# A change to a kernel

A Trainium2 kernel in Tile for eight cores. Each change is traced through the code before it is run; then its result is given, and at the end why.

## The inputs

From the reference program:

~~~python
D_MODEL = 1024
BATCH = 1
SEQ = 2048
DEPTH = 1
N_META = 16
D_MIX = D_MODEL
GLA_HEADS = 4
GLA_DK = D_MIX // 4 // GLA_HEADS
GLA_DV = D_MIX // 2 // GLA_HEADS
GLA_RANK = 16
GLA_TAU = 16.0
GLA_CHUNK = 64
GLA_PAD = GLA_CHUNK - N_META
SWA_HEADS = 8
SWA_KV_HEADS = 2
SWA_GROUP = SWA_HEADS // SWA_KV_HEADS
SWA_HD = D_MIX // 2 // SWA_HEADS
SWA_WINDOW = 128
SWA_BLOCK = 128
ROPE_DIM = SWA_HD // 4
ROPE_THETA = 500000.0
D_FF = 4 * D_MODEL
EPS = 1e-5
IN_SIZES = (GLA_HEADS * GLA_DK,
            GLA_HEADS * GLA_DK,
            GLA_HEADS * GLA_DV,
            GLA_HEADS * GLA_DV,
            GLA_RANK,
            SWA_HEADS * SWA_HD,
            SWA_KV_HEADS * SWA_HD,
            SWA_KV_HEADS * SWA_HD)
D_IN = sum(IN_SIZES)
kernel_name = "hybrid_gla_swa_sink_meta_layer"
_drawn_inputs = setup_float32
def setup_float32(seed: int = 0) -> dict:
    key = jax.random.key(0)
    ks = jax.random.split(key, 14)
    f32 = jnp.float32
    nrm = lambda k, shape, s: jax.random.normal(k, shape, f32) * s
    return {
        "x": nrm(ks[0], (BATCH, SEQ, D_MODEL), 1.0),
        "meta_tokens": nrm(ks[1], (N_META, D_MODEL), 1.0),
        "norm_mix_w": 1.0 + nrm(ks[2], (DEPTH, D_MODEL), 0.02),
        "w_in": nrm(ks[3], (DEPTH, D_MODEL, D_IN), D_MODEL ** -0.5),
        "w_gate_up": nrm(ks[4], (DEPTH, GLA_RANK, GLA_HEADS * GLA_DK), GLA_RANK ** -0.5),
        "b_gate": nrm(ks[5], (DEPTH, GLA_HEADS * GLA_DK), 0.1),
        "gla_norm_w": 1.0 + nrm(ks[6], (DEPTH, GLA_DV), 0.02),
        "sinks": nrm(ks[7], (DEPTH, SWA_HEADS), 1.0),
        "w_out": nrm(ks[8], (DEPTH, D_MIX, D_MODEL), D_MIX ** -0.5),
        "norm_ff_w": 1.0 + nrm(ks[9], (DEPTH, D_MODEL), 0.02),
        "w_ff1": nrm(ks[10], (DEPTH, D_MODEL, D_FF), D_MODEL ** -0.5),
        "w_ff2": nrm(ks[11], (DEPTH, D_FF, D_MODEL), D_FF ** -0.5),
        "final_norm_w": 1.0 + nrm(ks[12], (D_MODEL,), 0.02),
    }
def setup_float32(seed=0):
    import zlib
    import numpy as np
    out = dict(_drawn_inputs(seed))
    spreads = {}
    factors = {'norm_mix_w': 3.112,
     'b_gate': 2.82,
     'gla_norm_w': 6.356,
     'sinks': 64.0,
     'norm_ff_w': 10.108,
     'final_norm_w': 8.265}
    for name, (base, spread) in spreads.items():
        noise = np.random.default_rng([zlib.crc32(name.encode()), seed]).standard_normal(out[name].shape)
        drawn = base * np.exp(spread * noise) if base else spread * noise
        out[name] = __import__('jax').numpy.asarray(drawn.astype(out[name].dtype))
    for name, factor in factors.items():
        out[name] = (out[name] * factor).astype(out[name].dtype)
    return out
def setup_inputs():
    return {k: jnp.asarray(v).astype(jnp.bfloat16) for k, v in setup_float32(0).items()}
~~~

## The kernel

This version passes the check below.

~~~python
import numpy as np
import ml_dtypes
import concourse.bass as bass
import concourse.tile as tile
from concourse import mybir
from concourse.libnrt import PhysicalAddress, get_dma_mask_from_physical, logical_to_physical_core_id
F32 = mybir.dt.float32
BF = mybir.dt.bfloat16
U16 = mybir.dt.uint16
ACT = mybir.ActivationFunctionType
ALU = mybir.AluOpType
AX = mybir.AxisListType
EPS = 1e-5
NEG = -1e30
GROUPS = [list(range(8))]
def input_shard_spec():
    return {}
def _consts():
    P = 128
    ar = np.arange(P)
    ident = np.eye(P)
    rot = np.zeros((P, P))
    for h in range(2):
        for d in range(8):
            rot[h * 64 + d + 8, h * 64 + d] = -1.0
            rot[h * 64 + d, h * 64 + d + 8] = 1.0
    swap = np.roll(np.eye(P), 64, axis=1)
    rep = np.zeros((P, P))
    for h in range(8):
        for j in range(16):
            rep[j, h * 16 + j] = 1.0
    cmt = (ar[:, None] <= ar[None, :]).astype(float)
    tril = cmt.T.copy()
    vmm = np.zeros((P, 8))
    for h in range(8):
        vmm[h * 16:(h + 1) * 16, h] = 1.0
    parts = dict(cmt=cmt, rot=rot, swap=swap, rep=rep, tril=tril, vmm=vmm)
    offs, o = {}, 0
    for k, v in parts.items():
        offs[k] = (o, o + v.shape[1])
        o += v.shape[1]
    shared = np.concatenate(list(parts.values()), axis=1).astype(ml_dtypes.bfloat16)
    inv = 1.0 / (500000.0 ** (np.arange(0, 16, 2, dtype=np.float64) / 16))
    rope = np.zeros((8, P, 800))
    aux = np.zeros((8, P, 84), np.float32)
    for c in range(8):
        pos = np.concatenate([16 + 256 * c - 128 + np.arange(384), np.arange(16)]).astype(np.float64)
        ang = inv[:, None] * pos[None, :]
        cos = np.ones((64, 400))
        sin = np.zeros((64, 400))
        cos[:8] = cos[8:16] = np.cos(ang)
        sin[:8] = sin[8:16] = np.sin(ang)
        rope[c] = np.concatenate([np.tile(cos, (2, 1)), np.tile(sin, (2, 1))], axis=1)
        w = np.zeros((8, 8))
        for s in range(8):
            for t in range(s + 1, c):
                w[s, t] = 1.0
        w[7, :c] = 1.0
        msk = np.zeros(8)
        msk[:c] = 1.0
        msk[7] = 1.0
        aux[c, :, :64] = w.reshape(-1)
        aux[c, :, 72:80] = msk
        aux[c, :, 81] = NEG if c == 0 else 0.0
    return offs, ident.astype(ml_dtypes.bfloat16), shared, rope.astype(ml_dtypes.bfloat16), aux
def kernel(tc: tile.TileContext, ins: dict, outs: list) -> None:
    nc = tc.nc
    out = outs[0]
    offs, ident_np, shared_np, rope_np, aux_np = _consts()
    ident_d = nc.inline_tensor(ident_np, name="ident_tab")
    shared_d = nc.inline_tensor(shared_np, name="shared_tab")
    rope_d = nc.inline_tensor(rope_np, name="rope_tab")
    aux_d = nc.inline_tensor(aux_np, name="aux_tab")
    NSH = shared_np.shape[1]
    x2 = ins["x"][0]
    w_in = ins["w_in"][0].rearrange("(k p) c -> p k c", p=128)
    w_out = ins["w_out"][0].rearrange("(k p) c -> p k c", p=128)
    w1 = ins["w_ff1"][0].rearrange("(k p) c -> p k c", p=128)
    w2 = ins["w_ff2"][0].rearrange("(k p) c -> p k c", p=128)
    nc.scalar.preload_act_table_set("natural_log_exp_and_others")
    pid = nc.sync.partition_id()
    from contextlib import ExitStack
    with ExitStack() as es:
        cp = es.enter_context(tc.tile_pool(name="cp", bufs=1))
        wk = es.enter_context(tc.tile_pool(name="wk", bufs=2))
        ps = es.enter_context(tc.tile_pool(name="ps", bufs=4, space=bass.MemoryType.PSUM))
        php = es.enter_context(tc.tile_pool(name="ph", bufs=1))
        wp = es.enter_context(tc.tile_pool(name="wp", bufs=1))
        dr = es.enter_context(tc.tile_pool(name="dr", bufs=1, space=bass.MemoryType.DRAM))
        def T(shape, dt=BF, name="t"):
            return cp.tile(shape, dt, name=name)
        def PH(off, shape, dt=BF, name="ph"):
            return php.tile(shape, dt, name=name, offset=off)
        tags = dict(xn=("a2k", 3), fn=("a2k", 3), pts=("a2k", 3), sige=("a2k", 3), sq=("b2k", 2), hsq=("b2k", 2), ptc=("b2k", 2))
        tags["at"] = ("at", 2)
        for n_ in ("og", "qraw", "qt1", "qt2", "oswa", "kt1", "gsq"):
            tags[n_] = ("c1k", 4)
        def W(shape, dt=BF, name="w", bufs=2):
            tag, bufs = tags.get(name, (name, bufs))
            return wk.tile(shape, dt, name=name, tag=tag, bufs=bufs)
        nb = dict(acc=2, tr=2, f=2, o=2)
        def PA(shape=(128, 512), dt=F32, name="pa", tag="acc"):
            return ps.tile(list(shape), dt, name=name, tag=tag, bufs=nb[tag])
        def PT(shape, dt=BF, name="pt", tag="tr"):
            return ps.tile(list(shape), dt, name=name, tag=tag, bufs=nb[tag])
        def PO(shape=(128, 512), dt=F32, name="po"):
            return ps.tile(list(shape), dt, name=name, tag="o", bufs=2)
        V, S, PE, G = nc.vector, nc.scalar, nc.tensor, nc.gpsimd
        wz = T([128, 512], name="wz")
        V.memset(wz[:], 0.0)
        warm = PA(tag="o")
        for _ in range(13):
            PE.matmul(warm[:], lhsT=wz[:, 0:128], rhs=wz[:], start=True, stop=True)
        xo = T([128, 2, 1024], name="xo")
        xhm = PH(24576, [128, 2, 1024], name="xhm")
        for b in range(2):
            nc.sync.dma_start(out=xo[:, b, :], in_=x2[bass.ds(pid * 256 + b * 128, 128), :])
        nc.scalar.dma_start(out=xhm[0:16, 1, :], in_=ins["meta_tokens"][:, :])
        ident = T([128, 128], name="ident")
        nc.scalar.dma_start(out=ident[:], in_=ident_d[:, :])
        vec = T([32, 128], name="vec")
        vec2 = T([32, 128], name="vec2")
        wgu = T([128, 256], name="wgu")
        V.memset(vec[:], 0.0)
        V.memset(vec2[:], 0.0)
        V.memset(wgu[:], 0.0)
        nc.scalar.dma_start(out=vec[0:8, :], in_=ins["norm_mix_w"][0].rearrange("(k p) -> k p", p=128))
        nc.scalar.dma_start(out=vec[8:10, :], in_=ins["b_gate"][0].rearrange("(k p) -> k p", p=128))
        nc.scalar.dma_start(out=wgu[0:16, :], in_=ins["w_gate_up"][0])
        nc.gpsimd.dma_start(out=vec2[0:8, :], in_=ins["norm_ff_w"][0].rearrange("(k p) -> k p", p=128))
        nc.gpsimd.dma_start(out=vec2[8:9, :], in_=ins["gla_norm_w"][:, :])
        sh = T([128, NSH], name="sh")
        def C(k):
            a, b = offs[k]
            return sh[:, a:b]
        wg = {}
        sizes = dict(b=(1536, 2064), a=(0, 512), d=(512, 1024), c=(2064, 2320), e=(1024, 1536))
        held = []
        o = 0
        woff = {}
        for k, (lo, hi) in sizes.items():
            woff[k] = o
            o += 8 * (hi - lo) * 2
        hpid = (pid * 256 + 1920) % 2048
        rope = T([128, 800], name="rope")
        aux = T([128, 84], F32, name="aux")
        for k, (lo, hi) in sizes.items():
            wg[k] = wp.tile([128, 8, hi - lo], BF, name="win_" + k, offset=woff[k])
        snk = T([128, 8], name="snk")
        def load_w(k, a, b):
            return nc.sync.dma_start(out=wg[k][:, :, a:b], in_=w_in[:, :, sizes[k][0] + a:sizes[k][0] + b])
        load_w("b", 0, 128)
        load_w("a", 256, 512)
        nc.sync.dma_start(out=xhm[:, 0, :], in_=x2[bass.ds(hpid, 128), :])
        load_w("d", 0, 512)
        load_w("b", 128, 528)
        nc.sync.dma_start(out=aux[:], in_=aux_d[bass.ds(pid, 1)].rearrange("o p f -> (o p) f"))
        load_w("c", 0, 256)
        nc.sync.dma_start(out=rope[:], in_=rope_d[bass.ds(pid, 1)].rearrange("o p f -> (o p) f"))
        nc.sync.dma_start(out=sh[:], in_=shared_d[:, :])
        load_w("a", 0, 256)
        nc.sync.dma_start(out=snk[:], in_=ins["sinks"][0].partition_broadcast(128))
        held.append(load_w("e", 0, 512).ins)
        wo = wp.tile([128, 8, 1024], BF, name="wo", offset=69888)
        for i in range(2):
            d = nc.sync.dma_start(out=wo[:, :, i * 512:(i + 1) * 512], in_=w_out[:, :, i * 512:(i + 1) * 512])
            held.append(d.ins)
        fnw = T([128, 1024], name="fnw")
        w1t = []
        for i in range(8):
            t = wp.tile([128, 8, 512], BF, name=f"w1_{i}", offset=37120 + i * 8192 if i < 4 else (i - 4) * 8192)
            d = nc.sync.dma_start(out=t[:], in_=w1[:, :, i * 512:(i + 1) * 512])
            w1t.append(t)
            held.append(d.ins)
        held.append(nc.sync.dma_start(out=fnw[:], in_=ins["final_norm_w"][:].partition_broadcast(128)).ins)
        w2off = [86272, 90368, 32768] + [69888 + j * 4096 for j in range(4)] + [37120 + j * 4096 for j in range(8)] + [0]
        w2t = []
        for i in range(16):
            t = wp.tile([128, 2, 1024], BF, name=f"w2_{i}", offset=w2off[i])
            d = nc.sync.dma_start(out=t[:], in_=w2[:, 2 * i:2 * i + 2, :])
            held.append(d.ins)
            w2t.append(t)
        d0 = T([128, 2, 272], name="d0")
        G.memset(d0[:], 1.0)
        for c0 in (0, 128, 256):
            G.memset(d0[:, :, c0:c0 + 1], 0.0)
        bdm = T([128, 256], name="bdm")
        G.memset(bdm[:], 0.0)
        G.memset(bdm[0:64, 0:128], 1.0)
        G.memset(bdm[64:128, 128:256], 1.0)
        epst = T([128, 1], F32, name="epst")
        V.memset(epst[:], EPS)
        onet = T([128, 1], F32, name="onet")
        V.memset(onet[:], 1.0)
        vecT = [T([128, 32], F32, name=f"vecT{i}") for i in range(2)]
        nwc, bg = vecT[0][:, 0:8], vecT[0][:, 8:10]
        nfc, gnc = vecT[1][:, 0:8], vecT[1][:, 8:9]
        def cols():
            pv_ = PT([128, 2, 32])
            for i, v in enumerate((vec, vec2)):
                PE.transpose(pv_[:, i], v[:], ident[0:32, 0:32])
            for i in range(2):
                V.tensor_copy(out=vecT[i][:], in_=pv_[:, i])
            yield
        def keep_warm():
            while True:
                for _ in range(4):
                    PE.matmul(warm[:, 0:256], lhsT=wz[:, 0:128], rhs=wz[:, 0:256], start=True, stop=True)
                yield
        def rstd_of(ms, n, name, rows=128):
            l = W([128, n], F32, name=name + "l", bufs=4 if name == "rx" else 2)
            S.activation(out=l[0:rows], in_=ms, func=ACT.Ln, bias=epst[0:rows])
            r = W([128, n], F32, name=name + "r", bufs=4 if name == "rx" else 2)
            S.activation(out=r[0:rows], in_=l[0:rows], func=ACT.Exp, scale=-0.5)
            return r
        def transposed(dst, src, rows, col, tgs):
            cut = 5
            pt = [PT([128, cut, rows], tag=tgs[0]), PT([128, 8 - cut, rows], tag=tgs[1])]
            for k in range(8):
                PE.transpose(pt[k >= cut][:, k % cut, :], src[0:rows, k * 128:(k + 1) * 128], ident[0:rows, 0:rows])
            yield
            V.tensor_tensor(out=dst[:, 0:cut], in0=pt[0][:], in1=col[:, 0:cut, None].to_broadcast([128, cut, rows]), op=ALU.mult)
            for k in range(cut, 8):
                S.activation(out=dst[:, k], in_=pt[1][:, k - cut, :], func=ACT.Copy, scale=col[:, k:k + 1])
        uT = PH(0, [128, 8, 512], name="uT")
        G.memset(uT[:, :, 400:512], 0.0)
        def load_norm(s):
            rows = 16 if s == 3 else 128
            sq = W([128, 1024], BF, name="sq", bufs=2)
            ss = W([128, 1], F32, name="ss", bufs=4)
            xs = (xhm[:, 0], xo[:, 0], xo[:, 1], xhm[0:16, 1])[s]
            if s in (1, 3):
                S.activation(out=sq[0:rows], in_=xs, func=ACT.Square, scale=1 / 32, accum_out=ss[0:rows])
            else:
                V.scalar_tensor_tensor(out=sq[:], in0=xs, scalar=1 / 1024, in1=xs, op0=ALU.mult, op1=ALU.mult, accum_out=ss[:])
            yield
            r = rstd_of(ss[0:rows], 1, "rx", rows)
            yield
            xn = W([128, 1024], BF, name="xn")
            V.tensor_scalar(out=xn[0:rows], in0=xs, scalar1=r[0:rows], scalar2=None, op0=ALU.mult)
            dst = uT[:, :, s * 128:s * 128 + rows]
            yield from transposed(dst, xn, rows, nwc, (("f", "tr"), ("acc", "tr"), ("o", "f"), ("acc", "tr"))[s])
        def projT(w, c0, lo, hi, dst):
            for k in range(8):
                PE.matmul(dst, lhsT=w[:, k, c0:c0 + 128], rhs=uT[:, k, lo:hi], start=(k == 0), stop=(k == 7))
        def projN(w, c0, n, slot, dst):
            for k in range(8):
                PE.matmul(dst, lhsT=uT[:, k, slot * 128:(slot + 1) * 128], rhs=w[:, k, c0:c0 + n], start=(k == 0), stop=(k == 7))
        s16 = 1.0 / 16.0
        glr = T([128, 272], name="glr")
        zmin = PH(8192, [128, 2, 272], F32, name="zmin")
        zabs = PH(10368, [128, 2, 272], F32, name="zabs")
        B = T([128, 2, 272], F32, name="B")
        def gates_task():
            pl = PA([128, 272])
            projT(wg["b"], 0, 128, 400, pl[:])
            S.copy(out=glr[:], in_=pl[:])
            yield
            pz = [PA([128, 272], tag=("f", "o")[p]) for p in range(2)]
            for p in range(2):
                PE.matmul(pz[p][:], lhsT=wgu[:, p * 128:(p + 1) * 128], rhs=glr[:], start=True, stop=True)
                S.activation(out=zabs[:, p, :], in_=pz[p][:], func=ACT.Abs, bias=bg[:, p:p + 1])
            S.activation(out=zabs[:], in_=zabs[:], func=ACT.Exp, scale=-1.0)
            S.activation(out=zabs[:], in_=zabs[:], func=ACT.Ln, bias=onet[:])
            for p in range(2):
                V.tensor_scalar(out=zmin[:, p, :], in0=pz[p][:], scalar1=bg[:, p:p + 1], scalar2=0.0, op0=ALU.add, op1=ALU.min)
            yield
            V.tensor_tensor(out=zmin[:], in0=zmin[:], in1=zabs[:], op=ALU.subtract)
            V.tensor_tensor_scan(out=B[:].rearrange("p a b -> p (a b)"), data0=d0[:].rearrange("p a b -> p (a b)"), data1=zmin[:].rearrange("p a b -> p (a b)"), initial=0.0, op0=ALU.mult, op1=ALU.add)
        Bo = B[:, :, 0:256]
        B4 = Bo.rearrange("p a (g c) -> p a g c", c=64)
        B2 = Bo.rearrange("p a (g c) -> p a g c", c=128)
        kT = T([128, 2, 272], name="kT")
        vt = T([128, 3, 512], name="vt")
        def gk_task():
            for p in range(2):
                pk = PA([128, 272], tag=("acc", "f")[p])
                projT(wg["a"], 256 + p * 128, 128, 400, pk[:])
                yield
                V.tensor_copy(out=kT[:, p, :], in_=pk[:])
                yield
        def gv_task():
            for i, slot in enumerate((1, 2, 3)):
                pv = PA(tag=("o", "acc", "f")[i])
                projN(wg["d"], 0, 512, slot, pv[:])
                yield
                (V.tensor_copy if i == 1 else S.copy)(out=vt[:, i, :], in_=pv[:])
                yield
        cos, sin = rope[:, 0:400], rope[:, 400:800]
        kd = PH(34912, [128, 2, 384], name="kd")
        G.memset(kd[:, :, 272:384], 0.0)
        kbd = T([128, 2, 2, 400], name="kbd")
        G.memset(kbd[:], 0.0)
        qbd = PH(32864, [128, 2, 4, 2, 64], name="qbd")
        G.memset(qbd[:], 0.0)
        bend = T([128, 2, 3], F32, name="bend")
        Ed = PH(20992, [128, 2, 272], BF, name="Ed")
        ebl = T([128, 2, 2], F32, name="ebl")
        kdn = T([128, 6, 128], name="kdn")
        pay = T([128, 260], name="pay")
        S0c = T([128, 2, 256], name="S0c")
        Sm = T([128, 2, 128], name="Sm")
        gath = PH(28672, [128, 8, 260], name="gath")
        def states():
            V.tensor_scalar(out=bend[:, :, 0:2], in0=B2[:, :, :, 127], scalar1=s16, scalar2=None, op0=ALU.mult)
            V.tensor_scalar(out=bend[:, :, 2:3], in0=B[:, :, 271:272], scalar1=s16, scalar2=None, op0=ALU.mult)
            for p in range(2):
                for i, (lo, hi) in enumerate(((0, 128), (128, 256), (256, 272))):
                    S.activation(out=Ed[:, p, lo:hi], in_=B[:, p, lo:hi], func=ACT.Exp, scale=-s16, bias=bend[:, p, i:i + 1])
            S.activation(out=ebl[:], in_=bend[:, :, 0:2], func=ACT.Exp)
            yield
            ptk = PT([128, 6, 128])
            for p in range(2):
                V.tensor_tensor(out=kd[:, p, 0:272], in0=kT[:, p, :], in1=Ed[:, p, :], op=ALU.mult)
                for i in range(3):
                    PE.transpose(ptk[:, p * 3 + i, :], kd[:, p, i * 128:(i + 1) * 128], ident[:])
            yield
            gt32 = W([128, 2], F32, name="gt32")
            V.tensor_tensor(out=gt32[:], in0=B2[:, :, 0, 127], in1=B2[:, :, 1, 127], op=ALU.add)
            V.tensor_copy(out=pay[:, 256:258], in_=gt32[:])
            V.tensor_tensor(out=pay[:, 258:260], in0=gt32[:], in1=pay[:, 256:258], op=ALU.subtract)
            V.tensor_copy(out=kdn[:, 0:3], in_=ptk[:, 0:3])
            S.copy(out=kdn[:, 3:6], in_=ptk[:, 3:6])
            yield
            pS = [PA(), PA()]
            for i in (0, 1):
                for p in range(2):
                    PE.matmul(pS[i][:, p * 256:(p + 1) * 256], lhsT=kdn[:, p * 3 + i, :], rhs=vt[:, i, p * 256:(p + 1) * 256], start=True, stop=True)
            yield
            V.tensor_tensor(out=S0c[:], in0=pS[0][:].rearrange("p (a c) -> p a c", a=2), in1=bdm[:, None, :].to_broadcast([128, 2, 256]), op=ALU.mult)
            for h in range(2):
                r0, r1 = h * 64, h * 64 + 64
                for p in range(2):
                    last = V.scalar_tensor_tensor(
                        out=pay[r0:r1, p * 128:(p + 1) * 128],
                        in0=S0c[r0:r1, p, h * 128:(h + 1) * 128],
                        scalar=ebl[r0:r1, p, 1:2],
                        in1=pS[1][r0:r1, p * 256 + h * 128:p * 256 + (h + 1) * 128],
                        op0=ALU.mult,
                        op1=ALU.add,
                    )
            for d in held:
                tc.add_manual_dep(d, last.ins.name, mybir.DependencyInfo(mybir.DependencyClass.Sync, mybir.DependencyReason.DATA), reason="exchange first")
            yield
            with tc.collective(replica_groups=GROUPS, shared_outs=[gath[:]], sems=1) as cc:
                (recv,) = cc.sems
                inc = cc.remote_dma_broadcast_einops(gath[:], pay[:], remote_sem=recv, repeat="R p f -> S p R f")
                cc.wait_inc(recv, inc, acquire=[gath[:]])
            pm_ = PA()
            for p in range(2):
                PE.matmul(pm_[:, p * 256:(p + 1) * 256], lhsT=kdn[:, p * 3 + 2, :], rhs=vt[:, 2, p * 256:(p + 1) * 256], start=True, stop=True)
            for h in range(2):
                r0, r1 = h * 64, h * 64 + 64
                S.copy(out=Sm[r0:r1], in_=pm_[r0:r1, :].rearrange("p (a c) -> p a c", a=2)[:, :, h * 128:(h + 1) * 128])
        kraw = T([128, 400], name="kraw")
        kr = T([128, 400], name="kr")
        sv = T([128, 4, 128], name="sv")
        dv = T([128, 2, 128], name="dv")
        def swa_k():
            pk = PA([128, 400], tag="f")
            projT(wg["c"], 0, 0, 400, pk[:])
            S.copy(out=kraw[:], in_=pk[:])
            G.tensor_tensor(out=kr[:], in0=kraw[:], in1=cos, op=ALU.mult)
            yield
            prk = PA([128, 400], tag="f")
            PE.matmul(prk[:], lhsT=C("rot"), rhs=kraw[:], start=True, stop=True)
            t1 = W([128, 400], BF, name="kt1", bufs=1)
            V.tensor_tensor(out=t1[:], in0=prk[:], in1=sin, op=ALU.mult)
            V.tensor_tensor(out=kr[:], in0=kr[:], in1=t1[:], op=ALU.add)
            yield
            psw = PA([128, 400], tag="f")
            PE.matmul(psw[:], lhsT=C("swap"), rhs=kr[:], start=True, stop=True)
            for g in range(2):
                G.tensor_copy(out=kbd[g * 64:g * 64 + 64, g, g, :], in_=kr[g * 64:g * 64 + 64, :])
            S.copy(out=kbd[64:128, 0, 1, :], in_=psw[64:128, :])
            V.tensor_copy(out=kbd[0:64, 1, 0, :], in_=psw[0:64, :])
        def swa_v():
            pv = PA([128, 4, 128], tag="o")
            for s_ in range(4):
                projN(wg["c"], 128, 128, s_, pv[:, s_, :])
                if s_ == 1:
                    yield
            yield
            S.copy(out=sv[:], in_=pv[:])
            G.tensor_tensor(out=dv[:], in0=sv[:, 1:3, :], in1=sv[:, 0:2, :], op=ALU.subtract)
        qT = T([128, 2, 2, 128], name="qT")
        qr = T([128, 2, 4, 128], name="qr")
        def q_task(b):
            lo, hi = 128 + b * 128, 256 + b * 128
            pq = PA([128, 4, 128], tag=("f", "o")[b])
            for i in range(4):
                projT(wg["b"], 16 + i * 128, lo, hi, pq[:, i, :])
                if i == 1:
                    yield
            qraw = W([128, 4, 128], BF, name="qraw")
            S.activation(out=qraw[:], in_=pq[:], func=ACT.Copy, scale=0.125)
            yield
            pq2 = PA([128, 2, 128], tag="o")
            for p in range(2):
                projT(wg["a"], p * 128, lo, hi, pq2[:, p, :])
            yield
            S.activation(out=qT[:, b], in_=pq2[:], func=ACT.Copy, scale=0.125)
            yield
            prq = PA([128, 4, 128], tag=("f", "o")[b])
            PE.matmul(prq[:], lhsT=C("rot"), rhs=qraw[:], start=True, stop=True)
            t2 = W([128, 4, 128], BF, name="qt2")
            G.tensor_tensor(out=t2[:], in0=qraw[:], in1=cos[:, None, lo:hi].to_broadcast([128, 4, 128]), op=ALU.mult)
            yield
            t1 = W([128, 4, 128], BF, name="qt1")
            V.tensor_tensor(out=t1[:], in0=prq[:], in1=sin[:, None, lo:hi].to_broadcast([128, 4, 128]), op=ALU.mult)
            V.tensor_tensor(out=qr[:, b], in0=t1[:], in1=t2[:], op=ALU.add)
        vbd = T([128, 8, 64], name="vbd")
        def meta_v():
            vmm = C("vmm")
            pvm = PA([128, 128], tag="f")
            PE.matmul(pvm[:], lhsT=C("rep"), rhs=sv[:, 3, :], start=True, stop=True)
            for g in range(2):
                V.tensor_tensor(
                    out=vbd[:, g * 4:(g + 1) * 4, :],
                    in0=pvm[:, None, g * 64:(g + 1) * 64].to_broadcast([128, 4, 64]),
                    in1=vmm[:, g * 4:(g + 1) * 4, None].to_broadcast([128, 4, 64]),
                    op=ALU.mult,
                )
            yield
        Dm = PH(14720, [128, 2, 4, 64], F32, name="Dm")
        Eq = PH(18944, [128, 2, 4, 64], BF, name="Eq")
        Ek = PH(19968, [128, 2, 4, 64], BF, name="Ek")
        Eb = PH(22080, [128, 2, 256], BF, name="Eb")
        kk = T([128, 2, 2, 2, 64], name="kk")
        kk1 = T([128, 2, 2, 128], name="kk1")
        q2 = T([128, 2, 256], name="q2")
        cmt = C("cmt")
        ats = [None, None]
        def decays():
            V.tensor_tensor(out=Dm[:], in0=B4, in1=B4[:, :, :, 31:32].to_broadcast([128, 2, 4, 64]), op=ALU.subtract)
            cmd = W([128, 2, 2], F32, name="cmd")
            B22 = Bo.rearrange("p a (g i c) -> p a g i c", i=2, c=64)
            V.tensor_tensor(out=cmd[:], in0=B22[:, :, :, 1, 31], in1=B22[:, :, :, 0, 31], op=ALU.subtract)
            yield
            cm = T([128, 2, 2], F32, name="cm")
            S.activation(out=cm[:], in_=cmd[:], func=ACT.Exp, scale=s16)
            S.activation(out=Ek[:], in_=Dm[:], func=ACT.Exp, scale=-s16)
            S.activation(out=Eq[:], in_=Dm[:], func=ACT.Exp, scale=s16)
            S.activation(out=Eb[:], in_=Bo, func=ACT.Exp, scale=s16)
            yield
            kT4 = kT[:, :, 0:256].rearrange("p a (g c) -> p a g c", c=64)
            V.tensor_tensor(out=kk[:].rearrange("p a b h c -> p a (b h) c"), in0=kT4, in1=Ek[:], op=ALU.mult)
            for p in range(2):
                V.tensor_tensor(out=kk1[:, p, :, 0:64], in0=kk[:, p, :, 0, :], in1=cm[:, p, :, None].to_broadcast([128, 2, 64]), op=ALU.mult)
                G.tensor_copy(out=kk1[:, p, :, 64:128], in_=kk[:, p, :, 1, :])
        def intra(b):
            qTb = qT[:, b].rearrange("p a (g c) -> p a g c", c=64)
            for h in range(2):
                r0, r1 = h * 64, h * 64 + 64
                V.tensor_tensor(out=qbd[r0:r1, :, 2 * b:2 * b + 2, h, :], in0=qTb[r0:r1], in1=Eq[r0:r1, :, 2 * b:2 * b + 2], op=ALU.mult)
            V.tensor_tensor(out=q2[:, :, b * 128:(b + 1) * 128], in0=qT[:, b], in1=Eb[:, :, b * 128:(b + 1) * 128], op=ALU.mult)
            yield
            pa = PA([128, 4, 128], tag="o")
            for p in range(2):
                for i in range(2):
                    lhs = kk[:, p, b, :, :].rearrange("p h c -> p (h c)") if i == 0 else kk1[:, p, b, :]
                    PE.matmul(pa[:, 2 * p:2 * p + 2, i * 64:(i + 1) * 64], lhsT=lhs, rhs=qbd[:, p, b * 2 + i, :, :], start=True, stop=True)
            yield
            at = W([128, 4, 128], BF, name="at")
            ats[b] = at
            V.tensor_tensor(out=at[:], in0=pa[:], in1=cmt[:, None, :].to_broadcast([128, 4, 128]), op=ALU.mult)
        gates = [None, None]
        def out_gate(b):
            pr = PA(tag="f")
            projN(wg["e"], 0, 512, 1 + b, pr[:])
            yield
            e = W([128, 512], F32, name="sige")
            V.tensor_scalar(out=e[:], in0=pr[:], scalar1=-40.0, scalar2=None, op0=ALU.max)
            yield
            t = PH(24576 + b * 2048, [128, 512], F32, name=f"sigt{b}")
            S.activation(out=t[:], in_=e[:], func=ACT.Exp, scale=-1.0)
            S.activation(out=t[:], in_=t[:], func=ACT.Ln, bias=onet[:])
            S.activation(out=t[:], in_=t[:], func=ACT.Exp, scale=-1.0)
            gates[b] = gt = T([128, 4, 128], name=f"gate{b}")
            G.tensor_tensor(out=gt[:].rearrange("p h c -> p (h c)"), in0=e[:], in1=t[:], op=ALU.mult)
        tril = C("tril").bitcast(U16)
        oT = [T([128, 8, 128], name=f"oT{b}") for b in range(2)]
        def swa(b):
            den = W([128, 8], F32, name="den")
            ds = W([128, 8], F32, name="ds")
            pr = W([128, 8, 144], BF, name="prob")
            pts = W([128, 8, 128], BF, name="pts")
            ptc = W([128, 8, 128], BF, name="ptc")
            sc, pc, nm, ptp = [None] * 2, [None] * 2, [None] * 2, [None] * 2
            def scores(g):
                sc[g] = W([128, 4, 144], F32, name="sc", bufs=3)
                pm = PT([128, 4, 16], F32)
                pp = PA([128, 4, 128], tag="acc")
                pc[g] = PA([128, 4, 128], tag="acc")
                for i in range(2):
                    p = 2 * g + i
                    lq = qr[:, b, p, :]
                    PE.matmul(pp[:, 2 * i:2 * i + 2, :], lhsT=lq, rhs=kbd[:, g, :, b * 128:(b + 1) * 128], start=True, stop=True)
                    PE.matmul(pc[g][:, 2 * i:2 * i + 2, :], lhsT=lq, rhs=kbd[:, g, :, (b + 1) * 128:(b + 2) * 128], start=True, stop=True)
                    PE.matmul(pm[:, 2 * i:2 * i + 2, :], lhsT=lq, rhs=kbd[:, g, :, 384:400], start=True, stop=True)
                S.activation(out=sc[g][:, :, 0:128], in_=pp[:], func=ACT.Identity, bias=aux[:, 81 + b:82 + b])
                S.copy(out=sc[g][:, :, 128:144], in_=pm[:])
            def maxes(g):
                hs = slice(4 * g, 4 * g + 4)
                V.copy_predicated(out=sc[g][:, :, 0:128], mask=tril[:, None, :].to_broadcast([128, 4, 128]), data=pc[g][:])
                mx = W([128, 4], F32, name="mx")
                V.tensor_reduce(out=mx[:], in_=sc[g][:], axis=AX.X, op=ALU.max)
                V.tensor_tensor(out=mx[:], in0=mx[:], in1=snk[:, hs], op=ALU.max)
                nm[g] = W([128, 4], F32, name="nm")
                V.tensor_scalar(out=nm[g][:], in0=mx[:], scalar1=-1.0, scalar2=None, op0=ALU.mult)
                V.tensor_tensor(out=ds[:, hs], in0=snk[:, hs], in1=mx[:], op=ALU.subtract)
            def exps(g):
                ptp[g] = PT([128, 4, 128])
                for h in range(4):
                    S.activation(out=pr[:, 4 * g + h, :], in_=sc[g][:, h, :], func=ACT.Exp, bias=nm[g][:, h:h + 1], accum_out=den[:, 4 * g + h:4 * g + h + 1])
                    PE.transpose(ptp[g][:, h, :], pr[:, 4 * g + h, 0:128], ident[:])
            def probsT(g):
                hs = slice(4 * g, 4 * g + 4)
                S.copy(out=pts[:, hs], in_=ptp[g][:])
                V.tensor_tensor(out=ptc[:, hs], in0=ptp[g][:], in1=cmt[:, None, :].to_broadcast([128, 4, 128]), op=ALU.mult)
            scores(0)
            yield
            maxes(0)
            yield
            scores(1)
            yield
            maxes(1)
            yield
            exps(0)
            yield
            exps(1)
            prm = W([128, 8, 16], BF, name="prm")
            G.tensor_copy(out=prm[:], in_=pr[:, :, 128:144])
            S.activation(out=ds[:], in_=ds[:], func=ACT.Exp)
            yield
            probsT(0)
            yield
            probsT(1)
            V.tensor_tensor(out=den[:], in0=den[:], in1=ds[:], op=ALU.add)
            V.reciprocal(out=den[:], in_=den[:])
            ptm = PT([128, 128])
            PE.transpose(ptm[:], prm[:].rearrange("p h c -> p (h c)"), ident[:])
            pms = W([128, 128], BF, name="pms")
            S.copy(out=pms[:], in_=ptm[:])
            yield
            pov = PA([128, 8, 64])
            for h in range(8):
                g = h // 4
                PE.matmul(pov[:, h, :], lhsT=pts[:, h, :], rhs=sv[:, b, g * 64:(g + 1) * 64], start=(h == 0), stop=False, skip_group_check=True)
                PE.matmul(pov[:, h, :], lhsT=ptc[:, h, :], rhs=dv[:, b, g * 64:(g + 1) * 64], start=False, stop=False, skip_group_check=True)
            PE.matmul(pov[:], lhsT=pms[:], rhs=vbd[:], start=False, stop=True, skip_group_check=True)
            yield
            os_ = W([128, 8, 64], BF, name="oswa")
            V.tensor_tensor(out=os_[:], in0=pov[:], in1=den[:, :, None].to_broadcast([128, 8, 64]), op=ALU.mult)
            pto = PT([128, 4, 128])
            of = os_[:].rearrange("p h c -> p (h c)")
            for i in range(4):
                PE.transpose(pto[:, i, :], of[:, i * 128:(i + 1) * 128], ident[:])
            S.copy(out=oT[b][:, 4:8, :], in_=pto[:])
        Sin = T([128, 2, 256], name="Sin")
        Sb1 = T([128, 2, 256], name="Sb1")
        def incoming():
            Gs = W([128, 8, 2], F32, name="Gs")
            V.tensor_tensor(out=Gs[:], in0=gath[:, :, 256:258], in1=gath[:, :, 258:260], op=ALU.add)
            pw = W([128, 2, 8, 8], F32, name="pw", bufs=1)
            for p in range(2):
                V.tensor_tensor(
                    out=pw[:, p],
                    in0=aux[:, 0:64].rearrange("p (s t) -> p s t", t=8),
                    in1=Gs[:, :, p][:, None, :].to_broadcast([128, 8, 8]),
                    op=ALU.mult,
                )
            cf = T([128, 2, 8], F32, name="cf")
            V.tensor_reduce(out=cf[:], in_=pw[:], axis=AX.X, op=ALU.add)
            S.activation(out=cf[:], in_=cf[:], func=ACT.Exp, scale=s16)
            yield
            dg = T([128, 2, 8, 128], name="dg")
            G.tensor_tensor(out=cf[:], in0=cf[:], in1=aux[:, None, 72:80].to_broadcast([128, 2, 8]), op=ALU.mult)
            for p in range(2):
                (G, V)[p].tensor_tensor(
                    out=dg[:, p],
                    in0=ident[:, None, :].to_broadcast([128, 8, 128]),
                    in1=cf[:, p, 0:8, None].to_broadcast([128, 8, 128]),
                    op=ALU.mult,
                )
            psi = PA([128, 2, 128], tag="o")
            for p in (1, 0):
                for s_ in range(8):
                    PE.matmul(psi[:, p, :], lhsT=dg[:, p, s_, :], rhs=Sm[:, p, :] if s_ == 7 else gath[:, s_, p * 128:(p + 1) * 128], start=(s_ == 0), stop=(s_ == 7))
                yield
                V.tensor_tensor(
                    out=Sin[:, p, :].rearrange("q (h c) -> q h c", h=2),
                    in0=psi[:, p, None, :].to_broadcast([128, 2, 128]),
                    in1=bdm[:].rearrange("q (h c) -> q h c", h=2),
                    op=ALU.mult,
                )
                yield
            for p in range(2):
                V.scalar_tensor_tensor(out=Sb1[:, p, :], in0=Sin[:, p, :], scalar=ebl[:, p, 0:1], in1=S0c[:, p, :], op0=ALU.mult, op1=ALU.add)
        def gla(b):
            st = Sin if b == 0 else Sb1
            po = PA(tag="o")
            for h in range(4):
                PE.matmul(po[:, h * 128:(h + 1) * 128], lhsT=ats[b][:, h, :], rhs=vt[:, b, h * 128:(h + 1) * 128], start=(h == 0), stop=False, skip_group_check=True)
            for p in range(2):
                PE.matmul(po[:, p * 256:(p + 1) * 256], lhsT=q2[:, p, b * 128:(b + 1) * 128], rhs=st[:, p, :], start=False, stop=(p == 1), skip_group_check=True)
            yield
            ss = W([128, 4], F32, name="gss")
            for h in range(4):
                sq = W([128, 128], BF, name="gsq")
                S.activation(out=sq[:], in_=po[:, h * 128:(h + 1) * 128], func=ACT.Square, scale=128 ** -0.5, accum_out=ss[:, h:h + 1])
            r = rstd_of(ss[:], 4, "rg")
            yield
            og = W([128, 4, 128], BF, name="og")
            for h in range(4):
                V.scalar_tensor_tensor(out=og[:, h, :], in0=po[:, h * 128:(h + 1) * 128], scalar=r[:, h:h + 1], in1=gates[b][:, h, :], op0=ALU.mult, op1=ALU.mult)
            pto = PT([128, 4, 128])
            for i in range(4):
                PE.transpose(pto[:, i, :], og[:, i, :], ident[:])
            yield
            S.activation(out=oT[b][:, 0:4, :], in_=pto[:], func=ACT.Copy, scale=gnc)
        hres = [PH(28672 + b * 4096, [128, 1024], F32, name=f"hres{b}") for b in range(2)]
        fT = [PH(24576 + b * 2048, [128, 8, 128], name=f"fT{b}") for b in range(2)]
        def mix_out(b):
            ss = W([128, 2], F32, name="hss")
            ph = [PA(tag=("f", "acc")[b]) for _ in range(2)]
            def part(n, k0):
                for k in range(k0, k0 + 4):
                    PE.matmul(ph[n][:], lhsT=oT[b][:, k, :], rhs=wo[:, k, n * 512:(n + 1) * 512], start=(k == 0), stop=(k == 7))
            part(0, 0)
            part(1, 0)
            yield
            for n in range(2):
                part(n, 4)
                V.tensor_tensor(out=hres[b][:, n * 512:(n + 1) * 512], in0=ph[n][:], in1=xo[:, b, n * 512:(n + 1) * 512], op=ALU.add)
                sq = W([128, 512], BF, name="hsq")
                S.activation(out=sq[:], in_=hres[b][:, n * 512:(n + 1) * 512], func=ACT.Square, scale=1 / 32, accum_out=ss[:, n:n + 1])
            yield
            st = W([128, 1], F32, name="hst")
            V.tensor_tensor(out=st[:], in0=ss[:, 0:1], in1=ss[:, 1:2], op=ALU.add)
            r = rstd_of(st[:], 1, "rh")
            fn = W([128, 1024], BF, name="fn")
            for n in range(2):
                V.tensor_scalar(out=fn[:, n * 512:(n + 1) * 512], in0=hres[b][:, n * 512:(n + 1) * 512], scalar1=r[:], scalar2=None, op0=ALU.mult)
            yield from transposed(fT[b], fn, 128, nfc, ("tr", "tr"))
        tasks = dict(co=cols(), x0=load_norm(0), x1=load_norm(1), x2=load_norm(2), x3=load_norm(3), ga=gates_task(), gk=gk_task(), gv=gv_task(), st=states(), kv=swa_k(), sv=swa_v(), q0=q_task(0), q1=q_task(1), mv=meta_v(), de=decays(), i0=intra(0), i1=intra(1), g0=out_gate(0), g1=out_gate(1),
                     s0=swa(0), s1=swa(1), inc=incoming(), l0=gla(0), l1=gla(1), m0=mix_out(0), m1=mix_out(1))
        hT = [PH(b * 8192, [128, 32, 128], name=f"hT{b}") for b in range(2)]
        def ff1(b):
            for n4 in range(8):
                pf = PA([128, 4, 128], tag="f")
                for i in range(4):
                    for k in range(8):
                        PE.matmul(pf[:, i, :], lhsT=w1t[n4][:, k, i * 128:(i + 1) * 128], rhs=fT[b][:, k, :], start=(k == 0), stop=(k == 7))
                rl = PH(16384 + (n4 % 2) * 2048, [128, 4, 128], F32, name=f"rl{b}_{n4}")
                S.activation(out=rl[:], in_=pf[:], func=ACT.Relu)
                V.tensor_tensor(out=hT[b][:, n4 * 4:n4 * 4 + 4, :], in0=rl[:], in1=rl[:], op=ALU.mult)
                yield
        tasks["f0"] = ff1(0)
        tasks["f1"] = ff1(1)
        SCRIPT = """
            x3 x1 x2 x1 x1 co w x3 x2 x2 x1 x3 w x2 x3 w
            ga x0 x0 x0 ga gk x0 ga gk gk gk gv gv gv gv st q0 st st st q0 kv st gv gv st
            q0 q0 q0 kv sv q0 kv sv sv de de s0 mv de
            i0 s0 s0 i0 g0 s0 s0 i0 inc g0 s0 g0 s0 s0 g1 inc s0 inc inc inc l0 s0 inc s0 l0 l0 l0 g1 m0
            q1 q1 m0 q1 q1 g1 q1 m0 q1 i1
            m0 s1 s1 i1 f0 s1 i1 f0 s1 l1 f0 s1 l1 f0 s1 f0 s1 l1 f0 s1 l1 f0 s1 s1 f0 m1 m1 m1 m1
        """ + "f1 " * 8
        with tc.manual_schedule(engines={mybir.EngineType.PE, mybir.EngineType.Activation, mybir.EngineType.DVE}):
            warming = keep_warm()
            for name in SCRIPT.split():
                next(warming if name == "w" else tasks[name], None)
            for name, t_ in tasks.items():
                for _ in t_:
                    raise AssertionError(name)
        engs = [mybir.EngineType.Pool, mybir.EngineType.SP]
        rows = out[0].rearrange("(r s p) d -> r s p d", s=2, p=128)
        rv = [wp.tile([128, 7, 1024], BF, name=f"rv{b}", offset=4096 + b * 14336) for b in range(2)]
        with tc.collective(replica_groups=GROUPS, shared_outs=[rv[0][:], rv[1][:]], sems=8) as cc:
            for b in range(2):
                y = PH(20480 + b * 2048, [128, 1024], name=f"y{b}")
                if b == 0:
                    cuts = ((0, 512), (512, 1024))
                    yps = [PA(tag="o") for _ in cuts]
                    order = [(n, k) for k in range(32) for n in range(2)]
                else:
                    cuts = ((0, 512), (512, 768), (768, 1024))
                    yps = [PA(tag=t) for t in ("acc", "f", "acc")]
                    order = [(n, k) for n in range(3) for k in range(32)]
                for n, k in order:
                    lo, hi = cuts[n]
                    PE.matmul(yps[n][:, 0:hi - lo], lhsT=hT[b][:, k, :], rhs=w2t[k // 2][:, k % 2, lo:hi], start=(k == 0), stop=(k == 31))
                ss = W([128, 4], F32, name="yss")
                for n, (lo, hi) in enumerate(cuts):
                    V.tensor_tensor(out=hres[b][:, lo:hi], in0=yps[n][:, 0:hi - lo], in1=hres[b][:, lo:hi], op=ALU.add)
                    sq = W([128, 512], BF, name="hsq")
                    S.activation(out=sq[:, 0:hi - lo], in_=hres[b][:, lo:hi], func=ACT.Square, scale=1 / 32, accum_out=ss[:, n:n + 1])
                    V.tensor_tensor(out=hres[b][:, lo:hi], in0=hres[b][:, lo:hi], in1=fnw[:, lo:hi], op=ALU.mult)
                    if n:
                        V.tensor_tensor(out=ss[:, n:n + 1], in0=ss[:, n - 1:n], in1=ss[:, n:n + 1], op=ALU.add)
                r = rstd_of(ss[:, len(cuts) - 1:len(cuts)], 1, "rh")
                V.tensor_scalar(out=y[:, 0:640], in0=hres[b][:, 0:640], scalar1=r[:], scalar2=None, op0=ALU.mult)
                S.activation(out=y[:, 640:1024], in_=hres[b][:, 640:1024], func=ACT.Copy, scale=r[:])
                for arm in tc.SwitchCoreId(engs):
                    me, lg0 = arm.logical % 8, arm.logical - arm.logical % 8
                    phys = lambda lg: logical_to_physical_core_id(lg, arm.node_id_4, trn_type="TRN2")
                    sem = lambda q: cc.sems[7] if b == 0 else cc.sems[q - 1]
                    mask = lambda q: get_dma_mask_from_physical(phys(lg0 + q), phys(lg0))
                    if me == 0:
                        cc.wait_entry_barrier(synchronizes=[rv[b][:]])
                        nc.sync.dma_start(out=rows[0, b], in_=y[:])
                        if b == 0:
                            cc.wait_inc(sem(0), sum(mask(q).bit_count() for q in range(1, 8)), acquire=[rv[b][:]])
                            nc.sync.dma_start(out=rows[1:8, b].rearrange("r p d -> p r d"), in_=rv[b][:])
                        else:
                            for q in (1, 2, 4, 6, 5, 3, 7):
                                cc.wait_inc(sem(q), mask(q).bit_count(), acquire=[rv[b][:, q - 1, :]])
                                nc.sync.dma_start(out=rows[q, b], in_=rv[b][:, q - 1, :])
                    else:
                        dst = phys(lg0)
                        pa = PhysicalAddress.from_phys(dst, node_id=arm.node_id_4)
                        cc.remote_dma(
                            rv[b][:, me - 1, :],
                            y[:],
                            remote_sem=sem(me),
                            pid=pa.pnc,
                            routing_id=pa.rid,
                            dma_engine_mask=mask(me),
                        )
~~~

## The check

Each version is built for the chip and then run in the instruction-level simulator with its race detector on. The run must end, and the outputs must be finite and agree with the reference within bounds. A version can fail by a data race, a semaphore race, a deadlock, NaN or inf, wrong values, a read of memory that it has not written, or a refusal by the build. The simulator fills memory that was never written with NaN and refuses most reads of bytes that still belong to an earlier tile. Tile gives a tile its slot at its first write; tiles of one tag take their slots in the order in which the code first writes them, while other ready work may be reordered; a deadlock over slots is found when the kernel is built. The race detector takes semaphore waits and drains, with what follows from them, as order. Queue order serves between TensorE's matmuls and transposes, except in the row-tile case below; on another engine it does not order a compute instruction's write after an earlier compute instruction's read, whatever the distance. It also counts as data races, when nothing orders them, two engines on one PSUM bank and 32-partition quadrant, reads included; two matmuls from different row tiles of one tiling mode into one bank and quadrant; and two Pool instructions in which different Q7 cores both read or both write the same 16 partitions, the cores being counted from each operand's start partition. A wait on an engine's compute instruction covers its earlier compute instructions. Most reads of SBUF or PSUM bytes last written under another tensor's name are refused, padding included.

## Change 1, to the kernel above

~~~diff
--- before.py
+++ after.py
@@ -238,6 +238,7 @@
             yield
             xn = W([128, 1024], BF, name="xn")
             V.tensor_scalar(out=xn[0:rows], in0=xs, scalar1=r[0:rows], scalar2=None, op0=ALU.mult)
+            yield
             dst = uT[:, :, s * 128:s * 128 + rows]
             yield from transposed(dst, xn, rows, nwc, (("f", "tr"), ("acc", "tr"), ("o", "f"), ("acc", "tr"))[s])
         def projT(w, c0, lo, hi, dst):
@@ -346,6 +347,7 @@
                 (recv,) = cc.sems
                 inc = cc.remote_dma_broadcast_einops(gath[:], pay[:], remote_sem=recv, repeat="R p f -> S p R f")
                 cc.wait_inc(recv, inc, acquire=[gath[:]])
+            yield
             pm_ = PA()
             for p in range(2):
                 PE.matmul(pm_[:, p * 256:(p + 1) * 256], lhsT=kdn[:, p * 3 + 2, :], rhs=vt[:, 2, p * 256:(p + 1) * 256], start=True, stop=True)
@@ -360,7 +362,7 @@
             pk = PA([128, 400], tag="f")
             projT(wg["c"], 0, 0, 400, pk[:])
             S.copy(out=kraw[:], in_=pk[:])
-            G.tensor_tensor(out=kr[:], in0=kraw[:], in1=cos, op=ALU.mult)
+            V.tensor_tensor(out=kr[:], in0=kraw[:], in1=cos, op=ALU.mult)
             yield
             prk = PA([128, 400], tag="f")
             PE.matmul(prk[:], lhsT=C("rot"), rhs=kraw[:], start=True, stop=True)
@@ -371,7 +373,7 @@
             psw = PA([128, 400], tag="f")
             PE.matmul(psw[:], lhsT=C("swap"), rhs=kr[:], start=True, stop=True)
             for g in range(2):
-                G.tensor_copy(out=kbd[g * 64:g * 64 + 64, g, g, :], in_=kr[g * 64:g * 64 + 64, :])
+                (V, G)[g].tensor_copy(out=kbd[g * 64:g * 64 + 64, g, g, :], in_=kr[g * 64:g * 64 + 64, :])
             S.copy(out=kbd[64:128, 0, 1, :], in_=psw[64:128, :])
             V.tensor_copy(out=kbd[0:64, 1, 0, :], in_=psw[0:64, :])
         def swa_v():
@@ -404,7 +406,7 @@
             prq = PA([128, 4, 128], tag=("f", "o")[b])
             PE.matmul(prq[:], lhsT=C("rot"), rhs=qraw[:], start=True, stop=True)
             t2 = W([128, 4, 128], BF, name="qt2")
-            G.tensor_tensor(out=t2[:], in0=qraw[:], in1=cos[:, None, lo:hi].to_broadcast([128, 4, 128]), op=ALU.mult)
+            (V, G)[b].tensor_tensor(out=t2[:], in0=qraw[:], in1=cos[:, None, lo:hi].to_broadcast([128, 4, 128]), op=ALU.mult)
             yield
             t1 = W([128, 4, 128], BF, name="qt1")
             V.tensor_tensor(out=t1[:], in0=prq[:], in1=sin[:, None, lo:hi].to_broadcast([128, 4, 128]), op=ALU.mult)
@@ -441,6 +443,7 @@
             S.activation(out=cm[:], in_=cmd[:], func=ACT.Exp, scale=s16)
             S.activation(out=Ek[:], in_=Dm[:], func=ACT.Exp, scale=-s16)
             S.activation(out=Eq[:], in_=Dm[:], func=ACT.Exp, scale=s16)
+            yield
             S.activation(out=Eb[:], in_=Bo, func=ACT.Exp, scale=s16)
             yield
             kT4 = kT[:, :, 0:256].rearrange("p a (g c) -> p a g c", c=64)
@@ -626,12 +629,12 @@
             ph = [PA(tag=("f", "acc")[b]) for _ in range(2)]
             def part(n, k0):
                 for k in range(k0, k0 + 4):
-                    PE.matmul(ph[n][:], lhsT=oT[b][:, k, :], rhs=wo[:, k, n * 512:(n + 1) * 512], start=(k == 0), stop=(k == 7))
-            part(0, 0)
-            part(1, 0)
+                    PE.matmul(ph[n][:], lhsT=oT[b][:, k, :], rhs=wo[:, k, n * 512:(n + 1) * 512], start=(k == 4), stop=(k == 3))
+            part(0, 4)
+            part(1, 4)
             yield
             for n in range(2):
-                part(n, 4)
+                part(n, 0)
                 V.tensor_tensor(out=hres[b][:, n * 512:(n + 1) * 512], in0=ph[n][:], in1=xo[:, b, n * 512:(n + 1) * 512], op=ALU.add)
                 sq = W([128, 512], BF, name="hsq")
                 S.activation(out=sq[:], in_=hres[b][:, n * 512:(n + 1) * 512], func=ACT.Square, scale=1 / 32, accum_out=ss[:, n:n + 1])
@@ -659,12 +662,11 @@
         tasks["f0"] = ff1(0)
         tasks["f1"] = ff1(1)
         SCRIPT = """
-            x3 x1 x2 x1 x1 co w x3 x2 x2 x1 x3 w x2 x3 w
-            ga x0 x0 x0 ga gk x0 ga gk gk gk gv gv gv gv st q0 st st st q0 kv st gv gv st
-            q0 q0 q0 kv sv q0 kv sv sv de de s0 mv de
-            i0 s0 s0 i0 g0 s0 s0 i0 inc g0 s0 g0 s0 s0 g1 inc s0 inc inc inc l0 s0 inc s0 l0 l0 l0 g1 m0
-            q1 q1 m0 q1 q1 g1 q1 m0 q1 i1
-            m0 s1 s1 i1 f0 s1 i1 f0 s1 l1 f0 s1 l1 f0 s1 f0 s1 l1 f0 s1 l1 f0 s1 s1 f0 m1 m1 m1 m1
+            x3 x1 x2 co x1 x1 x1 x2 x2 x3 x3 x2 x3 w x1 w x2 x3 w
+            ga x0 x0 x0 ga x0 gk x0 ga gk gk gk gv st gv gv q0 st gv st st kv st
+            st q0 de kv q0 de q0 q0 kv q0 s0 i0 s0 s0 de de i0 g0 s0 sv sv inc s0 sv g0 i0
+            g0 s0 gv gv inc mv st inc s0 q1 inc inc s0 inc l0 s0 l0 l0 s0 l0 inc m0 q1 q1 q1 m0 g1 g1 m0 q1 q1 i1
+            m0 s1 s1 i1 f0 s1 i1 f0 s1 l1 f0 s1 l1 f0 g1 s1 f0 s1 l1 f0 s1 l1 f0 s1 s1 f0 m1 m1 m1 m1
         """ + "f1 " * 8
         with tc.manual_schedule(engines={mybir.EngineType.PE, mybir.EngineType.Activation, mybir.EngineType.DVE}):
             warming = keep_warm()
~~~

### Trace

1. The hunks, in order:
   - `load_norm`: a `yield` between the write of `xn` and the transposes (tags `a2k`, `f`, `acc`, `o`, `tr`).
   - `states`: a `yield` between the collective on `gath` and the `pm_`/`Sm` part (tag `acc`).
   - `swa_k`: `kr = kraw * cos` moves from `G` to `V`, and the `kbd` copy for g=0 moves to `V`.
   - `q_task`: `t2` for b=0 moves to `V` (tag `c1k`).
   - `decays`: a `yield` before the write of `Eb` at PH offset 22080.
   - `mix_out`: the k halves are swapped, with start at k=4 and stop at k=3 (tags `f`/`acc`).
   - `SCRIPT`: the order of all tasks changes.

2. `load_norm` now has five steps: square, rstd, xn, transposes, evacuation. Line 1 of the script holds x1 five times, x2 five times and x3 five times. Line 2 holds x0 five times. `co` writes `vecT` at position 4, before the first evacuation that reads `nwc`. The tag `tr` goes to co, x1, x3, x0. When x3 takes the slot of co, the copies out of `pv_` are already issued. `ga` starts after x1, x2 and x3 have filled uT columns 128 to 400. This part closes.

3. PSUM around `ga` and x0. `pz` takes `f` and `o` in ga step 2, ahead of x0's fourth step. Here `f` has held x2's tile, then `pz[0]`, then x0's tile. x0's tile falls on x2's slot, which x2 evacuated in line 1. `pz[1]` takes a slot that `warm` or x2's `o` tile held; x2 evacuated its tile in line 1, and the last matmul of `warm` is the last `w` of line 1. Both earlier users are finished in script order, so no cycle forms.

4. `swa_k` and `q_task` operands. `V` reads `kraw`, `cos` and `kr` from SBUF, all starting at partition 0. The copy `kbd[0:64, 0, 0, :]` starts input and output at partition 0. The operands are legal, and Tile makes the semaphores. `t2` on `V` for b=0 reads `qraw`, written two q0 steps earlier. Closed.

5. `mix_out`. The first loop runs k=4..7 with start at 4 and no stop. The second runs k=0..3 with stop at 3. The Trainium skill's PSUM page says the first matmul of a group clears the written bits and later ones add. Here k=4 clears and the other seven add, each n in its own bank. `oT[0][:, 4:8]` comes from the tenth s0 step, before m0. `oT[0][:, 0:4]` comes from the fourth l0 step, before the second m0. The sum is complete.

6. Step counts of `states`. It now has seven steps, and step 7 is `pm_` and `S.copy(out=Sm[r0:r1], ...)`. The script gives st five times in line 2, once in line 3 (the collective), and once in line 4 after `gv gv inc mv`. `vt[:, 2]` is read in step 7 and written by the sixth gv, just before. That input is in time.

7. Is `Sm` in time for its own reader? `incoming` step 1 ends after the Exp of `cf`. Step 2 builds `dg` and runs the matmuls for p=1, where s_=7 has `rhs=Sm[:, p, :]`. The script gives inc once in line 3 (`sv sv inc`). Line 4 begins `g0 s0 gv gv inc mv st inc`. The second inc thus emits the matmul on `Sm[:, 1, :]`, and the seventh st, the sole writer of `Sm`, comes two entries later. No memset touches `Sm`. On PE, which the manual schedule covers, the `psi` matmul stands before even the `pm_` matmuls. The read therefore precedes the only write.

8. Step counts of `decays`. The steps are now 1: `Dm` and `cmd`; 2: `cm`, `Ek`, `Eq`; 3: `Eb`; 4: `kk`, `kk1`. Line 3 reads `st q0 de kv q0 de q0 q0 kv q0 s0 i0 s0 s0 de de i0`. Two de steps stand before the first i0, and the third and fourth after it.

9. Does the first i0 need what de step 3 writes? `intra(0)` step 1 writes `qbd` from `qT` and `Eq`. Before its first `yield` it also runs `V.tensor_tensor(out=q2[:, :, 0:128], in0=qT[:, 0], in1=Eb[:, :, 0:128], op=ALU.mult)`. `Eq` exists by then, and `qT[:, 0]` was written by the fourth q0 step. `Eb` is written only by `S.activation(out=Eb[:], in_=Bo, ...)` in de step 3, two s0 entries later. The V instruction is traced before that write, so the dependency runs from read to later write, and nothing makes the read wait for data.

10. What lies in the bytes of `Eb`? It covers 22080 to 23104 per partition. `Ed` covers 20992 to 22080 and ends exactly there. xhm starts at 24576. `y0` covers 20480 to 22528 and `y1` 22528 to 24576, both written only at the end. Nothing has written the `Eb` range at this point, under any name. The read meets memory that was never written.

11. Remaining readers. `kk` and `kk1` come from de step 4, before the second i0. `Sin` is written by inc steps 3 and 5, and `Sb1` by step 6, ahead of the first l0. The second m0 writes `hres[0]` over `gath` after the last inc matmul. uT is last read by q1 and by g1's first step, before f0. `sigt1` at 26624 lies clear of `fT0` at 24576 to 26624, so the late third g1 does no harm there. `sv` has its three steps before `mv` and before the ninth s0. These hold.

12. Weighing. Two reads are placed ahead of their only writers by the script itself: `Eb` in the first i0, and `Sm` in the second inc. In both, the dependency runs from read to later write, so both are certain on every schedule. `Eb` comes first, in line 3. NaN in `q2` would be a consequence of that read, but the read of unwritten memory is met before it. A slot given only at first write could bring the refusal forward to the build, with the same cause. The forecast is a refused read of never-written memory, first at `Eb`.

Verdict before the run: it reads memory that it has not written, or goes out of bounds (chance of passing: 2 in 100).

### Result

The version read memory that it had not written, or went out of bounds.

~~~text
concourse.bass_interp.WorkerFailure: Worker process crashed during simulation: 1 (exit code 1), 2 (exit code 1), 3 (exit code 1), 4 (exit code 1), 5 (exit code 1), 6 (exit code 1), 7 (exit code 1), 8 (exit code 1)
Worker 1 raised RuntimeError: Attempt to read data for sbuf tensor Eb_269 (id: 82) accessed memory that's uninitialized
(The other workers' errors are in this exception's `raised`, and on stderr.)
~~~

## Trying a fix

Steps 8 to 10 found it: the message's `Eb_269` is the tile `Eb`, read in the first i0 before de step 3. Step 7's `Sm` is the same slip at the second inc. Each writer's script entry has to move ahead of its reader; the added yields stay.

~~~diff
--- before.py
+++ after.py
@@ -665,6 +665,6 @@
             x3 x1 x2 co x1 x1 x1 x2 x2 x3 x3 x2 x3 w x1 w x2 x3 w
             ga x0 x0 x0 ga x0 gk x0 ga gk gk gk gv st gv gv q0 st gv st st kv st
-            st q0 de kv q0 de q0 q0 kv q0 s0 i0 s0 s0 de de i0 g0 s0 sv sv inc s0 sv g0 i0
-            g0 s0 gv gv inc mv st inc s0 q1 inc inc s0 inc l0 s0 l0 l0 s0 l0 inc m0 q1 q1 q1 m0 g1 g1 m0 q1 q1 i1
+            st q0 de kv q0 de q0 q0 kv q0 s0 de i0 s0 s0 de i0 g0 s0 sv sv inc s0 sv g0 i0
+            g0 s0 gv gv st inc mv inc s0 q1 inc inc s0 inc l0 s0 l0 l0 s0 l0 inc m0 q1 q1 q1 m0 g1 g1 m0 q1 q1 i1
             m0 s1 s1 i1 f0 s1 i1 f0 s1 l1 f0 s1 l1 f0 g1 s1 f0 s1 l1 f0 s1 l1 f0 s1 s1 f0 m1 m1 m1 m1
         """ + "f1 " * 8
~~~

`Eb` is now written before `q2` reads it, `kk` and `kk1` still before the second i0, and `Sm` before the psi matmul. Step counts stay equal. `pm_` takes an acc slot that the fourth s0 released, and `vt[:, 2]` comes from the sixth gv just before. The f, o, tr and acc slots, recounted, show no cycle. What remains is a race or an order fault that the crash hid. Chance of passing: 88 in 100.

The patched version passed the check.

The run confirms that with both moves in `SCRIPT` the version passes; neither move was run alone, and the patched version was not run on a chip. Before `pm_`, the third s0 released the acc slot of its `pp` and the fourth released that of `pc[1]`, so both slots were free, not only the one of the fourth s0. The patch cures the fault by placing writers first, and keeps every `yield` of the change. It gives up placing the Exp into `Eb` after the second and third s0. Taking back the `yield` in `decays` would mend `Eb` too.

## Why change 1 failed

Tile takes dependencies from the order in which the code writes accesses, and here that order is the order of the steps in `SCRIPT`. A read placed ahead of its tile's only write gets no wait for it. In the kernel before the change, `Eb` was written in the second de step and all three de entries stood before the first i0. `Sm` was written in the sixth st, at the end of line 2, before any inc.

A chip is harmed too: the code orders the use of `Eb` before its computation, so `q2` for block 0 would be built from leftover bytes. Not run on a chip.

The trace in hindsight. The forecast was right. Steps 8 to 10 decided it, by counting the de steps before the first i0 and finding one writer of `Eb`.

Step 4 miscounts: `qraw` is written in q0's second step and `t2` reads it in the fifth, three steps later and not two. The order it relies on still holds, so the verdict does not change.

Step 7's second fault, `Sm` read in the second inc before its write, is in the code but the run stopped earlier, so it was not reported. The patched version lacks it: its line 4 begins `g0 s0 gv gv st inc`, with the seventh st ahead of the second inc. The result settles that the missing write of `Eb` is met first.

To carry over. When a `yield` is added inside a generator task or the script is reordered, recount which numbered step of each task now holds each write, and check that every read that needs the written value comes after it in the order of the script.
